# A change to a kernel

A Trainium2 kernel in raw Bass. Each change is traced through the code before it is run; then its result is given, and at the end why.

## The inputs

From the reference program:

~~~python
D_MODEL = 1024
BATCH = 1
SEQ = 512
DEPTH = 2
RG_WIDTH = D_MODEL // 2
RG_BLOCKS = 8
RG_BLOCK = RG_WIDTH // RG_BLOCKS
CONV_WIDTH = 4
RG_C = 8.0
GLA_HEADS = 4
GLA_VDIM = D_MODEL // 2
GLA_KDIM = GLA_VDIM // 2
GLA_HK = GLA_KDIM // GLA_HEADS
GLA_HV = GLA_VDIM // GLA_HEADS
GLA_LOWRANK = 16
GLA_GATE_TAU = 16.0
GLA_CHUNK = 64
EVEN_IN = 2 * RG_WIDTH + 2 * GLA_KDIM + 2 * GLA_VDIM + GLA_LOWRANK
MIX_WIDTH = RG_WIDTH + GLA_VDIM
FOX_HEADS = 16
FOX_HD = D_MODEL // FOX_HEADS
FOX_BLOCK = 128
ODD_IN = 4 * D_MODEL + FOX_HEADS
D_FF = 4 * D_MODEL
N_EVEN = (DEPTH + 1) // 2
N_ODD = DEPTH // 2
ALPHA = (2 * DEPTH) ** 0.25
BETA = (8 * DEPTH) ** -0.25
LN_EPS = 1e-5
RMS_EPS = 1e-6
HEAD_DIM = 64
ATTN_SCALE = HEAD_DIM ** -0.5
ROPE_THETA = 10000.0
Q_BLOCK = 128
NEG_INF = -1e30
NORM_EPS = 1e-6
A_HEADS = D_MODEL // (4 * HEAD_DIM)
A_KV_HEADS = max(1, A_HEADS // 2)
A_WINDOW = 128
B_HEADS = D_MODEL // (4 * HEAD_DIM)
B_KV_HEADS = 1
CMP_STRIDE = 16
SLC_LEN = 64
def setup_inputs(seed=0):
    out = dict(first_inputs(seed))
    for name, value in second_inputs(seed + 1).items():
        if name != "x":
            out[name + "_2"] = value
    return out
def setup_inputs(seed=0):
    import zlib
    import numpy as np
    out = dict(_drawn_inputs(seed))
    spreads = {}
    factors = {'ev_conv_b': 3.51,
     'ev_rg_ba': 54.325,
     'ev_rg_bx': 37.568,
     'ev_gla_w_up': 3.088,
     'ev_gla_b_up': 8.0,
     'ev_gla_norm_g': 6.621,
     'od_b_f': 37.488,
     'od_q_norm_g': 8.0,
     'od_k_norm_g': 8.0,
     'mlp_b1': 3.945,
     'mlp_b2': 2.772,
     'ada_b_2': 3.769,
     'attn_sinks_2': 8.0,
     'cmp_k_w1_2': 4.316,
     'cmp_k_w2_2': 4.387,
     'cmp_pe_k_2': 8.0,
     'cmp_pe_v_2': 8.0,
     'gdn_norm_2': 2.7}
    for name, (base, spread) in spreads.items():
        noise = np.random.default_rng([zlib.crc32(name.encode()), seed]).standard_normal(out[name].shape)
        drawn = base * np.exp(spread * noise) if base else spread * noise
        out[name] = jnp.asarray(drawn.astype(out[name].dtype))
    for name, factor in factors.items():
        out[name] = (out[name] * factor).astype(out[name].dtype)
    return out
~~~

## The kernel

This version passes the check below. Parts that the changes do not touch are left out, as marked.

~~~python
import collections
import numpy as np
import concourse.bass as bass
from concourse import mybir
from concourse.alu_op_type import AluOpType as ALU
P = 128
D = 1024
T = 512
KT = D // P
NTB = T // P
RING = 4
NSPLIT = 3
# ... lines 13 to 28 left out
N_CMP = T // 16 - 1
# ... lines 30 to 33 left out
class Columns:
    def __init__(self, items):
        self.at, self.n = {}, 0
        for name, width in items:
            self.at[name] = (self.n, width)
            self.n += width
# ... lines 40 to 109 left out
def wide_panels(w, per):
# ... lines 111 to 113 left out
    for a in range(0, KT, per):
        part = w[a:a + per].transpose(1, 0, 2).reshape(P, -1)
        out.append(np.pad(part, ((0, 0), (0, KT * P - part.shape[1]))))
    return out
def weight_panels(i):
    data = {}
    def put(w, *keys):
        panels = panels_of(np.asarray(w))
        per = len(panels) // len(keys)
        assert per * len(keys) == len(panels), keys
        for n, key in enumerate(keys):
            data[key] = list(panels[n * per:(n + 1) * per])
    def put_wide(w, per, *key):
        for n, panel in enumerate(wide_panels(np.asarray(w), per)):
# ... lines 128 to 132 left out
    def put_mlp(l):
        for half in range(2):
            a = slice(half * HALF * P, (half + 1) * HALF * P)
# ... lines 136 to 155 left out
    put(w[:, 4 * D:], ("fl",))
    for z, name in ((0, "fq"), (1, "fk"), (3, "fg")):
        put(w[:, z * D:z * D + D], *four(name, KT))
    for half in range(2):
        put_wide(w[:, 2 * D + half * 512:2 * D + half * 512 + 512], 2, "fv", half)
    put(i["od_w_out"][0], *four("fox_out", KT))
    put_mlp(1)
    for l in range(L2):
# ... lines 164 to 174 left out
        put(gu[:, 0:FF2], *[("gate", l, j) for j in range(FF2_T)])
# ... lines 176 to 182 left out
    for key in panel_keys():
# ... lines 184 to 209 left out
def panel_keys():
    def with_ada(panels, a, b):
        out, n = [], len(panels)
        for i, key in enumerate(panels):
# ... lines 214 to 222 left out
    def ffn(l):
        out = []
        for a in range(0, FF2_T, HALF):
            for j in range(a, min(a + HALF, FF2_T)):
                out += [("gate", l, j), ("gup", l, j)]
            out += [("fdown", l, a, m) for m in range(KT) for _ in range(-(-min(HALF, FF2_T - a) // KT))]
        return out
    def mixer(l):
        out = [("aq", l, 0), ("aq", l, 1), ("ak", l), ("bq", l, 0), ("bq", l, 1), ("kc", l), ("vc", l), ("ks", l)]
        out += [("tok", l, n) for n in range(3)] + [("conv", l, 0), ("conv", l, 1), ("z", l, 0)]
        out += [("conv", l, 2), ("conv", l, 3), ("conv", l, 4), ("z", l, 1), ("conv", l, 5), ("conv", l, 6), ("z", l, 2)]
        out += [("conv", l, m) for m in range(7, 12)] + [("z", l, 3)]
        return out + [("hyb_out", l, m) for m in range(KT)]
    keys = []
    for n in range(4):
        keys += [("ada", 2 * n), ("ada", 2 * n + 8), ("ada", 2 * n + 1), ("ada", 2 * n + 9), ("xr", n)]
    keys += [("q", 0), ("rg",), ("zl",), ("q", 1), ("k", 0), ("k", 1)]
# ... lines 240 to 247 stand in the diff
    return keys
class Ledger:
    def __init__(self, nc, table):
        self.nc, self.table, self.made, self.sems, self.value = nc, table, {}, {}, {}
    def sem(self, name):
        if name not in self.sems:
            self.sems[name] = self.nc.alloc_semaphore(name)
            self.value[name] = 0
        return self.sems[name]
    def step(self, name, by=1):
        sem = self.sem(name)
        self.value[name] += by
        return sem, by
    def mark(self, name, *event, by=1):
        sem = self.sem(name)
        self.value[name] += by
        self.also(name, *event)
        return sem, by
    def also(self, name, *event):
        assert event not in self.made, event
        self.made[event] = (name, self.value[name])
    def last(self, name):
        return self.sem(name), self.value[name]
    def at(self, *event):
        if not self.table:
            return self.sem("unknown"), 1
        name, value = self.table[event]
        return self.sem(name), value
def build(nc, io, table):
    ev = Ledger(nc, table)
    at, mark, step, last = ev.at, ev.mark, ev.step, ev.last
    v, s, g, pe, sp = nc.vector, nc.scalar, nc.gpsimd, nc.tensor, nc.sync
    B = [nc.alloc_psum_tensor(f"bank{k}", [P, 512], F32) for k in range(8)]
    KEYS = panel_keys()
    PANELS = {}
    for n, key in enumerate(KEYS):
        PANELS.setdefault(key, []).append(n)
# ... lines 285 to 290 left out
    UHI = sb_alias("in_high", nc.sbuf_base, [P, KT, T], F32R)
    ULO = sb("in_low", [P, KT, T], F32R)
# ... lines 293 to 297 left out
    WHI = sb("weights_high", [P, NSPLIT, KT * P], F32R)
    W2HI = sb_alias("work_3", nc.sbuf_base, [P, NSPLIT, KT * P], F32)
    WLO = sb("weights_low", [P, NSPLIT, KT * P], F32R)
    W2LO = sb_alias("work_4", nc.sbuf_base, [P, NSPLIT, KT * P], F32)
# ... lines 302 to 305 left out
    MH = sb("modulation_of_layer", [P, 48])
# ... lines 307 to 327 left out
    blk = lambda b: slice(b * P, b * P + P)
    chunk = lambda c: slice(c * 64, c * 64 + 64)
# ... lines 330 to 332 left out
    half = lambda z: slice(64 * z, 64 * z + 64)
# ... lines 334 to 336 left out
    u_split = lambda k: (UHI[:, k, :], ULO[:, k, :])
# ... lines 338 to 343 left out
    split_turn = {n: i for i, n in enumerate(split_panels)}
    ada_panels = {key[1]: n for n, key in enumerate(KEYS) if key[0] == "ada"}
    hyb_turn = lambda l: split_turn[PANELS[("hyb_out", l, 0)][0]]
    def ahead(key):
        turn = split_turn[PANELS[key][-1]]
        i = turn + NSPLIT - 1
        for l in range(L2):
            if turn < hyb_turn(l):
                i = min(i, hyb_turn(l))
        return split_panels[min(i, len(split_panels) - 1)] + 1
    XR, YR, Q, K_, GG, VT = 0, 4, 8, 10, 12, 16
    RT, IT, AT_ = 20, 24, 28
    EB, QD, KD, KE, T1, KET = 20, 22, 24, 26, 28, 30
    OG = [Q, Q + 1, K_, K_ + 1]
    vtok = lambda hp, c, hr: H[:, 12 + 2 * c + hp // 4, (hp % 4) * P + hr.start:(hp % 4) * P + hr.stop]
    ZL = TMP[0:16, 0, 0:T]
    LS = COL[:, 64:68]
    ket = H[:, KET:KET + 2, :].rearrange("p (b x) t -> p b (x t)", b=1)[:, 0, :].rearrange("p (b k) -> p b k", b=NTB)
    vt = H[:, VT:VT + 4, :]
    att = [H[:, XR + z, :] for z in range(2)]
    ST = H[:, AT_:AT_ + 4, :].rearrange("p a (c x) -> p (a c) x", c=2).rearrange("p c (m v) -> p c m v", m=2)
    kv_bank = lambda c: B[(2, 3, 6, 7)[2 * (c % 2) + c // 4]]
    kv_col = lambda c, hp: ((c // 2) % 2) * 256 + hp * P
    gla_banks = lambda hp: (B[4], B[5], B[2], B[3]) if hp == 0 else (B[6], B[7], B[4], B[5])
    NF = H[0:FOX_H, 31, :]
# ... lines 369 to 374 stand in the diff
    tok = wide(AV, 3).rearrange("p (b c) -> p b c", b=NTB)
    av, vsw, sm = (tok[:, :, n * P:n * P + P] for n in range(3))
    SMC = COL[:, 128:256]
    beta, gcol, gc, gl, bege, gle, lnq, lnk = (SMC[:, z * 16:z * 16 + 16] for z in range(8))
    ngc, brow, crow = gc, gl, lnq
    c4 = lambda ap: ap.rearrange("p (b h) -> p b h", b=NTB)
    xw = lambda ap: ap.rearrange("p (j n) -> p j n", j=16)
    hid = PT[:, 1, 0:4 * 32].rearrange("p (w m n) -> p w m n", w=2, m=2)
    kcmp, vcmp = H[:, CMP, 0:N_CMP], H[0:N_CMP, CMP, 64:128]
    GM, GF = COL[:, 96:104], COL[:, 104:112]
    UT, KDEC = 4, 8
    PMB, ATL, XM, XTM, PM, KBG, VBT, EG = range(8)
# ... lines 387 to 394 left out
    def split_tile(l, ahead_, h):
        z = (hyb_turn(l) + ahead_) % NSPLIT
# ... lines 397 to 403 left out
    out64 = lambda bank, z, b: bank[half(z), 64 * b:64 * b + 64]
# ... lines 405 to 409 left out
    def fox_items():
        items = []
        for hp in range(KT):
            q, k_ = (fox_tile(hp, z) for z in (0, 1))
            for b in reversed(range(NTB)):
                w_ = (b + 1) * P
                for e in range(2):
                    hr = slice(64 * e, 64 * e + 64)
                    items.append(dict(q=q[hr, b * P:w_], k=k_[hr, 0:w_], width=w_, out=B[6 + hp % 2][hr, b * P:w_],
# ... lines 419 to 421 left out
    def hyb_items():
        items = []
        add, mul, c0 = const("cmp_add"), const("cmp_mul"), CONST.at["band"][0]
        for hp in range(2):
            for b in range(NTB):
                lo = max(0, b - 1)
                w_ = (b + 1 - lo) * P
                for e in range(2):
                    h, hr = 2 * hp + e, slice(64 * e, 64 * e + 64)
                    items.append(dict(q=H[hr, AQ + hp, b * P:b * P + P], k=H[hr, AK2 + hp, lo * P:(b + 1) * P],
                                      mask=C[:, c0 + 2 * P - w_:c0 + 2 * P], width=w_, sink=vec2("sinks", h, h + 1),
# ... lines 433 to 435 left out
        for hp in range(2):
            for b in range(NTB):
                w_ = (b + 1) * P
                cols = slice(b * N_CMP, (b + 1) * N_CMP)
                gates = lambda n: sm[:, b, 32 + 4 * n + 2 * hp:34 + 4 * n + 2 * hp]
                causal = const("chunk_reset")[:, T - w_:T]
                halves = [(slice(64 * e, 64 * e + 64), B[5][64 * e:64 * e + 64, b * P:w_]) for e in range(2)]
                for hr, out in halves:
                    items.append(dict(q=H[hr, BQ + hp, b * P:w_], k=kcmp[hr, :], width=N_CMP, gates=gates(0), out=out,
                                      mask=add[:, cols], valid=mul[:, cols], v=[vcmp], start=True, stop=False))
                for hr, out in halves:
                    items.append(dict(q=H[hr, BQR + hp, b * P:w_], k=H[hr, KS2, 0:w_], width=w_, gates=gates(1), out=out,
                                      mask=causal, v=[vsw[:, c, 0:64] for c in range(b + 1)], start=False, stop=False))
                for hr, out in halves:
                    items.append(dict(q=H[hr, BQR + hp, b * P:w_], k=H[hr, KW2, 0:w_], width=w_, gates=gates(2), out=out,
# ... lines 451 to 471 left out
    cols_half = lambda g: slice(256 * g, 256 * g + 256)
    bank_of = {}
    B_of = lambda key: bank_of[key]
    def rope_raw(key):
        return H[:, BQ + key[2], :] if key[0] == "bq" else TMP[:, 0, 0:T]
    def hidden_ready(event, n, k, a=0):
        return (*event, a + n - 2) if k == 0 else (*event, a + n - 1) if k == n - 1 else None
    def tensor_program():
# ... lines 480 to 483 left out
        def gemm_bank(key):
            turns.append(key)
            bank_of[key] = B[len(turns) % 2]
            if len(turns) > 2:
                pe.wait_ge(*at("evicted", turns[-3]))
            return bank_of[key]
        def gemm_late(key, order, ready):
            bank, (n,) = gemm_bank(key), PANELS[key]
            z = split_turn[n] % NSPLIT
            pe.wait_ge(*at("low", n))
            for j in order:
                pe.wait_ge(*at(*ready(j)))
                cols = slice(j * P, j * P + P)
                high, low = u_split(j)
                pe.matmul(bank[:, :], WHI[:, z, cols], high, start=(j == order[0]), stop=False)
                pe.matmul(bank[:, :], WHI[:, z, cols], low, start=False, stop=False)
                ins = pe.matmul(bank[:, :], WLO[:, z, cols], high, start=False, stop=(j == order[-1]))
            ins.then_inc(*mark("panels_used", "used", n))
            ev.also("panels_used", "gemm", key)
        def gemm(key, x, ktiles=KT, ready=None):
            bank = gemm_bank(key)
            k = 0
            for n in PANELS[key]:
                z = split_turn[n] % NSPLIT
                pe.wait_ge(*at("low", n))
                for j in range(min(KT, ktiles - k)):
                    if ready is not None and ready(k) is not None:
                        pe.wait_ge(*at(*ready(k)))
                    cols = slice(j * P, j * P + P)
                    high, low = x(k)
                    pe.matmul(bank[:, :], WHI[:, z, cols], high, start=(k == 0), stop=False)
                    pe.matmul(bank[:, :], WHI[:, z, cols], low, start=False, stop=False)
                    ins = pe.matmul(bank[:, :], WLO[:, z, cols], high, start=False, stop=(k == ktiles - 1))
# ... lines 517 to 522 stand in the diff
                pe.wait_ge(*at("low", n))
            for k in range(KT + 2):
                between(k)
                for bank, n, j in zip(banks, used, (k, k - 2)):
                    if not 0 <= j < KT:
                        continue
                    if j == k:
                        pe.wait_ge(*at(*ready(k)))
                    z, cols = split_turn[n] % NSPLIT, slice(j * P, j * P + P)
                    high, low = x(j)
                    pe.matmul(bank[:, :], WHI[:, z, cols], high, start=(j == 0), stop=False)
                    pe.matmul(bank[:, :], WHI[:, z, cols], low, start=False, stop=False)
                    ins = pe.matmul(bank[:, :], WLO[:, z, cols], high, start=False, stop=(j == KT - 1))
# ... lines 536 to 543 stand in the diff
                for j in range(i * per, min(KT, (i + 1) * per)):
                    cols = slice((j - i * per) * width, (j - i * per + 1) * width)
                    for b in range(NTB):
                        out = banks[b][:, 0:width]
                        pe.matmul(out, UHI[:, j, blk(b)], WHI[:, z, cols], start=(j == 0), stop=False)
                        pe.matmul(out, UHI[:, j, blk(b)], WLO[:, z, cols], start=False, stop=False)
                        ins = pe.matmul(out, ULO[:, j, blk(b)], WHI[:, z, cols], start=False, stop=(j == KT - 1))
                ins.then_inc(*mark("panels_used", "used", n))
            ev.also("panels_used", *event)
        def gemm_four(name):
            for i in range(4):
                n, = PANELS[(name, i)]
                z = split_turn[n] % NSPLIT
                pe.wait_ge(*at("low", n))
                for j in (2 * i, 2 * i + 1):
                    pe.wait_ge(*at("u_low", j))
                    for m in range(4):
                        c = (j - 2 * i) * 512 + m * P
                        pe.matmul(B[4 + m][:, :], WHI[:, z, c:c + P], UHI[:, j, :], start=(j == 0), stop=False)
                        pe.matmul(B[4 + m][:, :], WHI[:, z, c:c + P], ULO[:, j, :], start=False, stop=False)
                        ins = pe.matmul(B[4 + m][:, :], WLO[:, z, c:c + P], UHI[:, j, :], start=False, stop=(j == KT - 1))
                ins.then_inc(*mark("panels_used", "used", n))
        def mean_of_sums(bank, event, total, tiles, ready):
            pe.wait_ge(*at("partial", *event))
            pe.matmul(bank[:, :], const("mean"), total, start=True, stop=False, skip_group_check=True)
            for z in range(2):
                pe.wait_ge(*at(*ready(KT - 2 + z)))
                ins = pe.matmul(bank[:, :], const("mean"), tiles[z], start=False, stop=z == 1, skip_group_check=True)
            ins.then_inc(*mark("tensor_means", *event, KT - 1))
        def mean_step(bank, src, k, event):
            ins = pe.matmul(bank[:, :], const("mean"), src, start=(k == 0), stop=(k == KT - 1), skip_group_check=True)
# ... lines 575 to 594 left out
        def project(key, i, ready, first=0):
            for m in range(first, KT):
                gemm(key(m), u_split, ready=ready if m == 0 else None)
# ... lines 598 to 601 left out
        def mlp(l, i):
            for half in range(2):
                if half == 0:
                    gemm_pair([("up", l, 0, 0), ("up", l, 0, 1)], u_split, lambda k: ("norm_out", "ln", i - 1, k))
                for j in range(2 if half == 0 else 0, HALF):
                    gemm(("up", l, half, j), u_split)
                for m in range(KT):
                    gemm(("down", l, half, m), h_split, HALF, ready=lambda k: hidden_ready(("up_low", l, half), HALF, k) if m == 0 else None)
                    if half and m == 4:
                        ln_shift(i)
        def even():
            gemm_four("xr")
            gemm(("q", 0), u_split)
            gemm(("zl",), u_split)
            n, = PANELS[("rg",)]
# ... lines 617 to 623 left out
            gemm(("q", 1), u_split)
            for m in range(4):
                pe.wait_ge(*at("rg_gate", 0, m))
                ins = pe.matmul(B[2 + m][:, :], w[:, 4 + m, :], H[:, XR + m, :], start=True, stop=True)
                if m == 3:
                    ins.then_inc(*mark("panels_used", "used", n))
                    ev.also("panels_used", "rg_sum", 1, m)
                else:
                    ins.then_inc(*mark("tensor_even", "rg_sum", 1, m))
            gemm(("k", 0), u_split)
            gemm(("k", 1), u_split)
            pe.wait_ge(*at("rg_gate", 1, 3))
            pe.wait_ge(*at("evicted", ("xr", 3)))
            gemm_tok(("v",), 4, 2, 512, ("v",), B[4:8])
            for m in range(2):
# ... lines 639 to 642 left out
                gemm(("yr", m), u_split)
            gemm(("yr", 2), u_split)
            gemm(("yr", 3), u_split)
# ... lines 646 to 652 left out
            gemm(("gg", 0), u_split)
# ... lines 654 to 671 left out
            gemm(("gg", 1), u_split)
            gemm(("gg", 2), u_split)
            def gla_out(hp):
                if hp:
                    pe.wait_ge(*at("gla_intra", 0, 1))
                banks = gla_banks(hp)
                for e in range(2):
                    h = 2 * hp + e
                    for b in range(NTB):
                        for z in range(2):
                            o = 64 * z
                            pe.matmul(banks[z][:, e * 256 + b * 64:e * 256 + b * 64 + 64], vt[o:o + 64, b, h * P:h * P + P],
                                      att[e][o:o + 64, b * P + hp * 64:b * P + hp * 64 + 64], start=True, stop=True)
                for c in range(8):
                    for e in range(2):
                        ho = 64 * e
                        ins = pe.matmul(banks[2 + e][:, chunk(c)], ST[ho:ho + 64, c, hp, :],
# ... lines 689 to 692 left out
            gemm(("gg", 3), u_split)
# ... lines 694 to 700 left out
        def paired_attention(name, items, probs, turn_banks, slots, begin, fill, out_free):
            n = len(items) // 2
            for d in range(slots):
                if d < n:
# ... lines 705 to 708 left out
                    for z in range(2):
                        it, w = items[2 * d + z], items[2 * d + z]["width"]
# ... lines 711 to 713 left out
                if 2 <= d <= n + 1:
                    out_free(d - 2)
                    pair = [(items[i], PT[0:min(P, items[i]["width"]), i % 2, :]) for i in (2 * d - 4, 2 * d - 3)]
# ... lines 717 to 724 left out
                for z in range(2):
                    if z:
                        fill(d, 1)
                    if 1 <= d <= n:
                        i = 2 * d - 2 + z
                        w, bank = items[i]["width"], turn_banks[i % len(turn_banks)]
                        pe.wait_ge(*at(*name, "probs", i))
                        if i >= len(turn_banks):
                            pe.wait_ge(*at(*name, "turned", i - len(turn_banks)))
                        for c in range(0, w, P):
                            cw = min(P, w - c)
                            ins = pe.transpose(bank[0:cw, c:c + P], probs[i % 4][:, c:c + cw], ident)
                        ins.then_inc(*mark("tensor_attention", *name, "turns", i))
        def fox():
            gemm(("fl",), u_split, ready=lambda k: ("norm_out", "ln", 1, k))
            gemm_tok(("fv", 0), 4, 2, 512, ("fv", 0), B[4:8])
            def norm(hp, z):
                bank = gemm_bank(("fnorm", hp, z))
# ... lines 743 to 765 stand in the diff
                    if d == 0:
                        pe.wait_ge(*at("fv_out", 1, NTB - 1))
                    if d >= 8:
                        pe.wait_ge(*at("fox_mix", d // 4 - 2))
            paired_attention(("fox",), fox_items(), FOX_PROBS, [B[4], B[5]], FOX_SLOTS, begin, fill, out_free)
        def hybrid(l):
            ropes = [("aq", l, 0), ("aq", l, 1), ("ak", l), ("bq", l, 0), ("bq", l, 1), ("ks", l)]
            def turn(i):
                if i:
                    pe.wait_ge(*at("rope_sin", ropes[i - 1]))
                pe.wait_ge(*at("rope_in", ropes[i]))
                ins = pe.matmul(B[2][:, :], const("rot"), rope_raw(ropes[i]), start=True, stop=True)
# ... lines 778 to 798 left out
            conv = lambda m: gemm(("conv", l, m), u_split)
            z = lambda m: gemm(("z", l, m), u_split)
            gemm_pair(ropes[0:2], u_split, lambda k: ("norm_out", "mix", l, k))
            turn(0)
            for i in range(2, 5):
                gemm(ropes[i], u_split)
                turn(i - 1)
            gemm(("kc", l), u_split)
            turn(4)
            gemm(("vc", l), u_split)
            gemm(("ks", l), u_split)
            gemm_tok(("tok", l), 3, 3, N_TOK, ("tok", l), B[4:8])
# ... lines 811 to 867 left out
            for m in range(1, KT):
                gemm(("hyb_out", l, m), u_split)
            mean_square(("hyb", l))
            for a in range(0, FF2_T, HALF):
                tiles = min(HALF, FF2_T - a)
                for j in range(a, a + tiles):
                    if j == 0:
                        gemm_pair([("gate", l, 0), ("gup", l, 0)], u_split, lambda k: ("norm_out", "ffn", l, k))
                    else:
                        gemm(("gate", l, j), u_split)
                        gemm(("gup", l, j), u_split)
                for m in range(KT):
                    gemm(("fdown", l, a, m), h_split, tiles,
# ... lines 881 to 884 left out
        def attention_and_delta(l):
# ... lines 886 to 888 left out
            def fill(d, part):
                if (d, part) in STEPS:
                    delta_step(l, *STEPS[d, part])
                for h in NORM_HEADS.get((d, part), ()):
# ... lines 893 to 899 left out
        def delta_step(l, name, *which):
# ... lines 901 to 911 left out
            elif name == "tok":
# ... lines 913 to 916 left out
                for bank, src in ((ga(h), 4 + h), (gb_(h), 8 + h)):
                    for b in range(NTB):
                        ins = pe.transpose(bank[:, blk(b)], H[:, src, blk(b)], ident)
                ins.then_inc(*mark("tensor_gdn", "gdn_tok", l, h))
            elif name == "kk":
# ... lines 922 to 925 left out
                for bank, src in ((ga(h), 4 + h), (gb_(h), h)):
                    for b in range(NTB):
                        for z in range(2):
                            ins = pe.matmul(out64(bank, z, b), H[:, 4 + h, chunk(2 * b + z)], H[:, src, chunk(2 * b + z)],
                                            start=True, stop=True)
                ins.then_inc(*mark("tensor_gdn", "gdn_kk", l, h))
            elif name == "xt":
# ... lines 933 to 941 left out
            elif name == "p":
# ... lines 943 to 955 left out
            elif name == "q":
# ... lines 957 to 966 left out
            elif name == "last":
# ... lines 968 to 975 left out
            elif name == "uw":
# ... lines 977 to 994 left out
            elif name == "scan":
# ... lines 996 to 1008 left out
            elif name == "kv":
# ... lines 1010 to 1023 left out
        gemm_pair([("even_out", 0), ("even_out", 1)], u_split, lambda k: ("even_low", k),
# ... lines 1025 to 1039 left out
    def vector_program():
        prepared = 0
        def low(n):
            z = split_turn[n] % NSPLIT
            v.wait_ge(*at("high", n))
            v.tensor_tensor(WLO[:, z, :], ring[:, n % RING, :], WHI[:, z, :].bitcast(F32),
                            ALU.subtract).then_inc(*mark("weights_low", "low", n))
# ... lines 1047 to 1053 left out
        def prepare(upto):
            nonlocal prepared
            while prepared < upto:
                n = prepared
                prepared += 1
                if KEYS[n][0] == "ada":
                    modulation(n, KEYS[n][1])
                elif n in split_turn:
                    low(n)
# ... lines 1063 to 1075 left out
        def partial_sum(sem, total, tiles, m, event):
            if 1 <= m <= KT - 3:
                if ev.value.get(sem):
# ... lines 1079 to 1090 left out
        def gated(key, m, gcol_, event):
            prepare(ahead(key))
            v.wait_ge(*at("gemm", key))
            v.scalar_tensor_tensor(X[:, m, :], B_of(key)[:, :], gcol_[:, m:m + 1], X[:, m, :], ALU.mult,
                                   ALU.add).then_inc(*mark("residual", "evicted", key))
            ev.also("residual", *event)
# ... lines 1097 to 1101 left out
        def ln_shift(i, m, alpha):
# ... lines 1103 to 1116 left out
            elif m in (5, 6):
# ... lines 1118 to 1164 left out
        def norm_split(event, gain, shift, root, ready=None):
# ... lines 1166 to 1169 left out
            for k in range(KT):
                if ready is not None:
                    v.wait_ge(*at(*ready, k))
                v.scalar_tensor_tensor(H[:, STAGE + k, :], X[:, k, :], gain(k), root, ALU.mult, ALU.mult).then_inc(
# ... lines 1174 to 1181 left out
        def input_low(k, src, high, event):
            v.wait_ge(*at(*high))
            v.tensor_tensor(ULO[:, k, :], src, UHI[:, k, :].bitcast(F32), ALU.subtract).then_inc(
                *mark("vector_norm", *event))
        def hidden_low(at_, tmp, high, event):
            v.wait_ge(*at(*high))
# ... lines 1188 to 1337 left out
        def paired_attention(name, items, probs, turn_banks, slots, bias, fill, end):
            n, sem = len(items) // 2, "vector_attention"
            for d in range(slots):
                c = 8 * (d % 4)
                if d < n:
                    for z in range(2):
                        i = 2 * d + z
                        it, w = items[i], items[i]["width"]
# ... lines 1346 to 1352 left out
                if d < n:
# ... lines 1354 to 1365 left out
                    for z in range(2):
                        i, t1 = 2 * d + z, COL[:, c + 2 + z:c + 3 + z]
                        it, p = items[i], probs[i % 4][:, 0:items[i]["width"]]
# ... lines 1369 to 1374 left out
                if 1 <= d <= n:
                    i = 2 * d - 1
                    w, bank = items[i]["width"], turn_banks[i % len(turn_banks)]
                    rows, cols = min(P, w), P * -(-w // P)
                    v.wait_ge(*at(*name, "turns", i))
                    v.tensor_copy(PT[0:rows, 1, 0:cols], bank[0:rows, 0:cols]).then_inc(*mark(sem, *name, "turned", i))
                if d >= 2:
                    end(d - 2)
        def fox():
            sem = "vector_fox"
            z, tmp = TMP[0:FOX_H, 0, 0:T], TMP[0:FOX_H, 1, 0:T]
            prepare(ahead(("fl",)))
            softplus_neg(sem, H[0:FOX_H, 30, :], z, tmp, "fl")
            v.tensor_tensor_scan(NF, const("ones", FOX_H)[:, 0:1].broadcast_to([FOX_H, T]), H[0:FOX_H, 30, :], 0.0,
                                 ALU.mult, ALU.add).then_inc(*mark(sem, "forget"))
            v.tensor_scalar(QG, vec1("fox_qg"), 0.125, None, ALU.mult).then_inc(*step(sem))
            v.wait_ge(*last(sem))
            def normed(hp, z):
                dst = fox_tile(hp, z)
                v.wait_ge(*at("fox_rms", hp, z))
                v.scalar_tensor_tensor(dst, dst, QG if z == 0 else vec1("fox_kg"), H[:, 9, :], ALU.mult,
# ... lines 1396 to 1406 stand in the diff
                v.wait_ge(*at("bias_landed", 2 * hp + e))
                v.tensor_tensor(part, part, const("causal"), ALU.add).then_inc(*step("vector_attention"))
                v.wait_ge(*last("vector_attention"))
# ... lines 1410 to 1419 stand in the diff
            def end(d):
                if d % 4 == 3:
                    hp = d // 4
                    v.wait_ge(*at("fox", "product", d))
                    v.wait_ge(*at("fox_gate", hp))
                    v.tensor_tensor(M[:, hp, :], B[6 + hp % 2][:, :], fox_tile(hp, 2), ALU.mult).then_inc(
                        *mark(sem, "fox_mix", hp))
            paired_attention(("fox",), fox_items(), FOX_PROBS, [B[4], B[5]], FOX_SLOTS, bias, fill, end)
            for k in (KT - 2, KT - 1):
                input_low(k, M[:, k, :], ("fox_high", k), ("fox_low", k))
        def hybrid(l):
            sem = "vector_hybrid"
# ... lines 1432 to 1439 left out
            def rope(key, dst):
                prepare(ahead(key))
                v.wait_ge(*at("rope_turn", key))
                if ev.value.get(sem):
# ... lines 1444 to 1513 left out
            gate = MH[:, 16:24]
            for m in range(KT):
                gated(("hyb_out", l, m), m, gate, ("x_new", "hyb", l, m))
                square_sum(("hyb", l), m - 1)
            rms_norm(("ffn", l), GF, MH[:, 24:32])
            gate = MH[:, 40:48]
            for a in range(0, FF2_T, HALF):
                tiles = min(HALF, FF2_T - a)
                for j in range(a, a + tiles):
                    tmp = TMP[:, j % 2, 0:T]
                    prepare(ahead(("gup", l, j)))
                    v.wait_ge(*at("evicted", ("gate", l, j)))
                    v.wait_ge(*at("gemm", ("gup", l, j)))
                    v.tensor_tensor(tmp, B_of(("gup", l, j))[:, :], tmp, ALU.mult).then_inc(
                        *mark("vector_mlp", "evicted", ("gup", l, j)))
                    hidden_low(j - a, tmp, ("gup_high", l, j), ("gup_low", l, j))
                for m in range(KT):
                    v.wait_ge(*last("residual"))
                    gated(("fdown", l, a, m), m, gate, ("x_new", "ffn", l, a, m))
                    if a + HALF >= FF2_T:
                        square_sum(("ffn", l), m - 1)
        def attention_and_delta(l):
            def fill(d, part):
                if d == 0:
                    delta_columns(l, part)
                if (d, part) in STEPS:
                    delta_step(l, *STEPS[d, part])
                if (d, part) == (HYB_SLOTS - 2, 0):
                    gated_half(l, 1)
                if d == HYB_SLOTS - 1:
                    for h in (2 * part, 2 * part + 1):
# ... lines 1545 to 1547 left out
                    for h in (2 * part, 2 * part + 1):
# ... lines 1549 to 1556 left out
        def delta_columns(l, part):
            sem = "vector_gdn"
            if part == 0:
# ... lines 1560 to 1573 left out
        def delta_step(l, name, *which):
# ... lines 1575 to 1594 left out
            elif name == "tok":
# ... lines 1596 to 1601 left out
            elif name == "kk":
# ... lines 1603 to 1608 left out
                else:
# ... lines 1610 to 1614 left out
                    ev.also(sem, "gdn_xtm", l, h - 1)
                    inner(e, h)
            elif name == "xt":
                level(which[0], 1)
            elif name == "p":
# ... lines 1620 to 1627 left out
            elif name == "q":
# ... lines 1629 to 1634 left out
            elif name == "last":
# ... lines 1636 to 1639 left out
            elif name == "uw":
# ... lines 1641 to 1643 left out
            elif name == "scan":
# ... lines 1645 to 1657 left out
            elif name == "kv":
# ... lines 1659 to 1672 left out
        for n in range(4):
# ... lines 1674 to 1679 left out
            prepare(PANELS[("xr", n)][0] + 1)
# ... lines 1681 to 1698 left out
    def scalar_program():
        prepared = 0
        def high(n):
            i = split_turn[n]
            s.wait_ge(landed[n % RING], 16 * (n // RING + 1))
            if i >= NSPLIT:
                s.wait_ge(*at("used", split_panels[i - NSPLIT]))
            s.activation(WHI[:, i % NSPLIT, :], ring[:, n % RING, :], ACT.Copy).then_inc(*mark("weights_high", "high", n))
        def prepare(upto):
            nonlocal prepared
            while prepared < upto:
                n = prepared
                prepared += 1
                if n in split_turn:
                    high(n)
        def evict(key, dst, func=ACT.Copy, view=lambda z: z, **kw):
            prepare(ahead(key))
            s.wait_ge(*at("gemm", key))
            s.activation(dst, view(B_of(key)[:, :]), func, **kw).then_inc(*mark("scalar_evict", "evicted", key))
        def evict_blocks(gemm_event, last_panel, banks, dst, width, event):
            prepare(ahead(last_panel))
            s.wait_ge(*at(*gemm_event))
            for b in range(NTB):
                s.activation(dst(b), banks[b][:, 0:width], ACT.Copy).then_inc(*mark("scalar_evict", *event, b))
# ... lines 1723 to 1734 left out
        def inv_sqrt(sem, bank, eps, out, event, scale=1.0, key=None):
            s.activation(out, bank[:, :], ACT.Ln, bias=EPS[eps], scale=scale).then_inc(
# ... lines 1737 to 1739 left out
        def residual(key, m, gcol_, bias, before):
            prepare(ahead(key))
            s.wait_ge(*at("gemm", key))
# ... lines 1743 to 1745 left out
            if bias is None:
                s.activation(tmp, B_of(key)[:, :], ACT.Copy, scale=gcol_[:, m:m + 1]).then_inc(
                    *mark("scalar_evict", "evicted", key))
            else:
                s.activation(tmp, B_of(key)[:, :], ACT.Identity, scale=gcol_[:, m:m + 1], bias=bias[:, m:m + 1]).then_inc(
# ... lines 1751 to 1822 left out
        def even():
# ... lines 1824 to 1826 left out
            s.wait_ge(*at("used", PANELS[("xr", 3)][0]))
# ... lines 1828 to 1897 left out
            def root(h):
                s.wait_ge(*at("gla_norm", h))
                inv_sqrt(sem, B[2 + h], 1e-6, H[:, IT + h, :], ("gla_rms", h), scale=1.0 / P)
# ... lines 1901 to 1907 left out
            root(0)
            square(1)
            root(1)
            for h in range(4):
                input_high(4 + h, M[:, 4 + h, :], ("gla_mix", h), ("even_high", 4 + h))
                if h < 2:
                    root(2 + h)
        def paired_attention(name, items, probs, turn_banks, slots, fill, end):
            n, sem = len(items) // 2, "scalar_attention"
            for d in range(slots):
                c = 8 * (d % 4)
                if d < n:
                    for z in range(2):
                        i = 2 * d + z
                        p, nm = probs[i % 4][:, 0:items[i]["width"]], COL[:, c + z:c + z + 1]
# ... lines 1923 to 1929 left out
                if 1 <= d <= n:
                    i = 2 * d - 2
                    w, bank = items[i]["width"], turn_banks[i % len(turn_banks)]
                    rows, cols = min(P, w), P * -(-w // P)
                    s.wait_ge(*at(*name, "turns", i))
                    s.activation(PT[0:rows, 0, 0:cols], bank[0:rows, 0:cols], ACT.Copy).then_inc(*mark(sem, *name, "turned", i))
# ... lines 1936 to 1938 left out
        def fox():
# ... lines 1940 to 1942 left out
            evict(("fl",), z, ACT.Identity, view=lambda b: b[0:FOX_H, :], bias=vec1("fox_bf", rows=FOX_H))
            s.wait_ge(*at("evicted", ("fl",)))
            softplus(sem, z, tmp, "fl")
            evict_blocks(("fv", 0), ("fv", 0, 3), B[4:8], lambda b: H[:, 12 + 2 * b, :], 512, ("fv_out", 0))
            def raw(hp, z):
                key, tile = ("fk" if z else "fq", hp), fox_tile(hp, z)
                evict(key, tile)
                s.wait_ge(*at("evicted", key))
                s.activation(H[:, 8 + 2 * z, :], tile, ACT.Square).then_inc(*mark(sem, "fox_square", hp, z))
            def root(hp, z):
                s.wait_ge(*at("fox_mean", hp, z))
                if z:
                    s.wait_ge(*at("fox_q", hp))
                elif hp:
                    s.wait_ge(*at("fox_k", hp - 1))
                inv_sqrt(sem, B_of(("fnorm", hp, z)), 1e-6, H[:, 9, :], ("fox_rms", hp, z), key=("fnorm", hp, z))
            def gate(hp):
                gt = fox_tile(hp, 2)
                if hp > 1:
                    s.wait_ge(*at("fox_mix", hp - 2))
                evict(("fg", hp), gt, ACT.Exp, scale=-1.0)
                s.wait_ge(*at("evicted", ("fg", hp)))
                s.activation(gt, gt, ACT.Ln, bias=1.0).then_inc(*step(sem))
# ... lines 1966 to 1987 stand in the diff
            for k in (KT - 2, KT - 1):
                input_high(k, M[:, k, :], ("fox_mix", k), ("fox_high", k))
        def hybrid(l):
            sem = "scalar_hybrid"
            if l:
                s.wait_ge(*at("gdn_mix", l - 1, 3))
            if l == 0:
                s.wait_ge(*at("gla_cum", 1))
                s.dma_start(const("chunk_reset"), io["causal"]).then_inc(*mark("causal_landed", "causal", by=16))
            s.dma_start(V2[:, :], io["vec2"][l]).then_inc(*mark("vectors_landed", "vec2", l, by=16))
            s.wait_ge(*at("vec2", l))
            s.wait_ge(*at("mods_hyb", l))
            rms_norm(("mix", l), ("in", 0) if l == 0 else ("ffn", l - 1), MH[:, 0:8])
            def rope(key, scale, before):
# ... lines 2002 to 2004 left out
                ev.also("scalar_evict", "rope_in", key)
# ... lines 2006 to 2038 left out
            for name, dst in (("kc", KC), ("vc", VC)):
                key = (name, l)
                prepare(ahead(key))
                s.wait_ge(*at("gemm", key))
                s.activation(M[0:64, dst, :], B_of(key)[0:64, :], ACT.Copy).then_inc(*step("scalar_evict"))
                s.wait_ge(*at("cmp_edge", name, l))
                s.activation(M[64:P, dst, 0:T - 1], B_of(key)[64:P, 1:T], ACT.Copy).then_inc(
# ... lines 2046 to 2111 left out
            for a in range(0, FF2_T, HALF):
                tiles = min(HALF, FF2_T - a)
                for j in range(a, a + tiles):
# ... lines 2115 to 2117 left out
                    evict(("gate", l, j), tmp, ACT.Silu)
# ... lines 2119 to 2127 left out
        def attention_and_delta(l):
            def fill(d, part):
                if (d, part) == (0, 0):
# ... lines 2131 to 2135 left out
                if (d, part) in STEPS:
                    delta_step(l, *STEPS[d, part])
                for h in NORM_HEADS.get((d, part), ()):
                    s.wait_ge(*at("gdn_norm", l, h))
                    inv_sqrt("scalar_gdn", norm_bank(h), 1e-6, ulo(4 + h), ("gdn_rms", l, h), scale=1.0 / P)
                for h in {(HYB_SLOTS - 1, 0): (0, 1), (HYB_SLOTS - 1, 1): (2, 3)}.get((d, part), ()):
# ... lines 2142 to 2148 left out
        def delta_step(l, name, *which):
# ... lines 2150 to 2157 left out
            elif name == "tok":
# ... lines 2159 to 2161 left out
                for dst, bank, scale in ((gw(e, VBT), gb_(h), beta), (H[:, KDEC + h, :], ga(h), gle)):
                    if scale is gle:
                        s.wait_ge(*at("gdn_kbg", l, h))
                    for b in range(NTB):
                        ins = s.activation(dst[:, blk(b)], bank[:, blk(b)], ACT.Copy, scale=c4(scale)[:, b, h:h + 1])
                        ins.then_inc(*(mark(sem, "gdn_kdec", l, h) if scale is gle and b == NTB - 1 else step(sem)))
            elif name == "xt":
# ... lines 2169 to 2171 left out
            elif name == "p":
# ... lines 2173 to 2176 left out
            elif name == "uw":
# ... lines 2178 to 2184 left out
            elif name == "scan":
# ... lines 2186 to 2188 left out
            elif name == "kv":
# ... lines 2190 to 2193 left out
                if c in (3, 7):
                    cols = cols_half(c // 4)
                    s.wait_ge(*last(sem))
                    s.activation(U[:, 4:8, cols], M[:, 4:8, cols], ACT.Square).then_inc(*mark(sem, "gdn_square", l, c // 4))
# ... lines 2198 to 2206 left out
        for n in range(4):
            prepare(PANELS[("xr", n)][0] + 1)
# ... lines 2209 to 2244 left out
    def sync_program():
        for n, key in enumerate(KEYS):
# ... lines 2247 to 2253 left out
            if n >= RING:
# ... lines 2255 to 2257 left out
                elif before[0] == "rg":
                    sp.wait_ge(*at("used", n - RING))
                else:
                    sp.wait_ge(*at("low", n - RING))
# ... lines 2262 to 2267 left out
    return ev.made
# ... lines 2269 to 2295 left out
~~~

## The check

Each version is built for the chip and then run in the instruction-level simulator with its race detector on. The run must end, and the outputs must be finite and agree with the reference within bounds. A version can fail by a data race, a semaphore race, a deadlock, NaN or inf, wrong values, a read of memory that it has not written, or a refusal by the build. The simulator fills memory that was never written with NaN and refuses most reads of bytes that still belong to an earlier tile.

## Change 1, to the kernel above

~~~diff
--- before.py
+++ after.py
@@ -240,8 +240,9 @@
     keys += with_ada([("v", n) for n in range(4)] + [(n, m) for n in ("yr", "gg") for m in range(4)], 16, 24)
     keys += with_ada([("even_out", m) for m in range(KT)], 24, 40)
     keys += with_ada(mlp(0), 40, 96)
-    keys += [("fl",)] + [("fv", 0, n) for n in range(4)] + [("fq", 0)] + [("fv", 1, n) for n in range(4)]
-    keys += [("fk", 0), ("fg", 0)] + [(n, hp) for hp in range(1, KT) for n in ("fq", "fk", "fg")]
+    keys += [("fl",)] + [("fv", 0, n) for n in range(4)] + [("fq", 0), ("fk", 0)] + [("fv", 1, n) for n in range(4)]
+    for hp in range(KT):
+        keys += [("fq", hp + 1), ("fk", hp + 1), ("fg", hp)] if hp < KT - 1 else [("fg", hp)]
     keys += [("fox_out", m) for m in range(KT)]
     keys += with_ada(mlp(1), 96, 160)
     keys += mixer(0) + with_ada(ffn(0), 160, 192) + mixer(1) + ffn(1)
@@ -369,6 +370,7 @@
     QG = COL[:, 80:81]
     fox_tile = lambda hp, z: H[:, 4 * (hp % 2) + z, :]
     fox_bias = lambda hd: H[:, 20 + hd % 4, :]
+    FOX_FILL = ((("fq", 0, 0, 7),), (("fq", 0, 7, 8), ("fk", 0, 0, 4)), (("fk", 0, 4, 8),), (("fg", -1, 0, 8),))
     FOX_PROBS = [PB[:, 0, :], PB[:, 1, :], PB[:, 2, :], H[:, 24, :]]
     AK, KC, VC, KSW, XK = 4, 5, 6, 7, 30
     AQ, BQ, BQR, AV, VSW, SM, CMP, KS2, KW2, AK2 = 16, 18, 20, 22, 23, 24, 25, 26, 27, 28
@@ -517,6 +519,21 @@
                     k += 1
                 ins.then_inc(*mark("panels_used", "used", n))
             ev.also("panels_used", "gemm", key)
+        def gemm_some(key, a, b):
+            bank = gemm_bank(key) if a == 0 else B_of(key)
+            n, = PANELS[key]
+            z = split_turn[n] % NSPLIT
+            if a == 0:
+                pe.wait_ge(*at("low", n))
+            for j in range(a, b):
+                cols = slice(j * P, j * P + P)
+                high, low = u_split(j)
+                pe.matmul(bank[:, :], WHI[:, z, cols], high, start=(j == 0), stop=False)
+                pe.matmul(bank[:, :], WHI[:, z, cols], low, start=False, stop=False)
+                ins = pe.matmul(bank[:, :], WLO[:, z, cols], high, start=False, stop=(j == KT - 1))
+            if b == KT:
+                ins.then_inc(*mark("panels_used", "used", n))
+                ev.also("panels_used", "gemm", key)
         def gemm_pair(keys, x, ready, between=lambda k: None):
             banks, used = [gemm_bank(key) for key in keys], [PANELS[key][0] for key in keys]
             for n in used:
@@ -536,8 +553,9 @@
                     if j == KT - 1:
                         ins.then_inc(*mark("panels_used", "used", n))
                         ev.also("panels_used", "gemm", keys[used.index(n)])
-        def gemm_tok(name, panels, per, width, event, banks):
+        def gemm_tok(name, panels, per, width, event, banks, between=lambda i: None):
             for i in range(panels):
+                between(i)
                 n, = PANELS[(*name, i)]
                 z = split_turn[n] % NSPLIT
                 pe.wait_ge(*at("low", n))
@@ -743,23 +761,25 @@
                 pe.wait_ge(*at("fox_square", hp, z))
                 ins = pe.matmul(bank[:, :], const("mean64"), H[:, 8 + 2 * z, :], start=True, stop=True)
                 ins.then_inc(*mark("tensor_fox", "fox_mean", hp, z))
+            def first_norms(i):
+                if i == 2:
+                    norm(0, 0)
+                    norm(0, 1)
             gemm(("fq", 0), u_split)
+            gemm(("fk", 0), u_split)
             pe.wait_ge(*at("fv_out", 0, NTB - 1))
-            gemm_tok(("fv", 1), 4, 2, 512, ("fv", 1), B[4:8])
-            norm(0, 0)
-            gemm(("fk", 0), u_split)
-            gemm(("fg", 0), u_split)
-            norm(0, 1)
+            gemm_tok(("fv", 1), 4, 2, 512, ("fv", 1), B[4:8], first_norms)
             def begin(d):
                 if d % 4 == 0:
                     pe.wait_ge(*at("fox_k", d // 4))
             def fill(d, part):
                 hp, r = d // 4 + 1, d % 4
-                if hp >= KT:
-                    return
-                if part == 0 and r < 3:
-                    gemm((("fq", "fk", "fg")[r], hp), u_split)
-                if part == 1 and r in (1, 2):
+                if part == 0 and hp < KT:
+                    for name, of, a, b in FOX_FILL[r]:
+                        gemm_some((name, hp + of), a, b)
+                if part == 0 and hp == KT:
+                    gemm_some(("fg", KT - 1), 2 * r, 2 * r + 2)
+                if part == 1 and r in (1, 2) and hp < KT:
                     norm(hp, r - 1)
             def out_free(d):
                 if d % 4 == 0:
@@ -1396,11 +1416,11 @@
                                        ALU.mult).then_inc(*mark(sem, "fox_q" if z == 0 else "fox_k", hp))
             prepare(ahead(("fv", 0, 3)))
             prepare(ahead(("fq", 0)))
+            prepare(ahead(("fk", 0)))
+            prepare(ahead(("fv", 1, 1)))
+            normed(0, 0)
+            normed(0, 1)
             prepare(ahead(("fv", 1, 3)))
-            normed(0, 0)
-            prepare(ahead(("fk", 0)))
-            prepare(ahead(("fg", 0)))
-            normed(0, 1)
             def bias(i):
                 hp, b, e = i // 8, NTB - 1 - (i % 8) // 2, i % 2
                 part = fox_bias(2 * hp + e)[:, blk(b)]
@@ -1410,10 +1430,12 @@
             def fill(d, part):
                 hp, r = d // 4 + 1, d % 4
                 if hp < KT:
-                    if part == 0 and r < 3:
-                        prepare(ahead((("fq", "fk", "fg")[r], hp)))
+                    if part == 0 and r != 2:
+                        prepare(ahead((("fq", hp), ("fk", hp), None, ("fg", hp - 1))[r]))
                     if part == 1 and r in (1, 2):
                         normed(hp, r - 1)
+                elif part == 0 and r == 0:
+                    prepare(ahead(("fg", KT - 1)))
                 elif hp == KT and part == 1 and r < 3:
                     for k in (2 * r, 2 * r + 1):
                         input_low(k, M[:, k, :], ("fox_high", k), ("fox_low", k))
@@ -1966,22 +1988,29 @@
                 s.wait_ge(*last(sem))
                 s.activation(gt, gt, ACT.Exp, scale=-1.0).then_inc(*mark(sem, "fox_gate", hp))
             raw(0, 0)
+            raw(0, 1)
+            prepare(ahead(("fv", 1, 1)))
+            root(0, 0)
+            root(0, 1)
             evict_blocks(("fv", 1), ("fv", 1, 3), B[4:8], lambda b: H[:, 13 + 2 * b, :], 512, ("fv_out", 1))
-            root(0, 0)
-            raw(0, 1)
-            gate(0)
-            root(0, 1)
             def fill(d, part):
                 hp, r = d // 4 + 1, d % 4
+                if part == 0 and r == 3 and hp <= KT:
+                    gate(hp - 1)
                 if hp < KT:
                     if part == 0:
-                        if r < 2:
-                            raw(hp, r)
+                        if r == 0:
+                            prepare(ahead(("fq", hp)))
+                        elif r == 1:
+                            raw(hp, 0)
+                            prepare(ahead(("fk", hp)))
                         elif r == 2:
-                            gate(hp)
+                            raw(hp, 1)
                     elif r in (1, 2):
                         root(hp, r - 1)
                 elif hp == KT and part == 0 and r < 3:
+                    if r == 0:
+                        prepare(ahead(("fg", KT - 1)))
                     for k in (2 * r, 2 * r + 1):
                         input_high(k, M[:, k, :], ("fox_mix", k), ("fox_high", k))
             paired_attention(("fox",), fox_items(), FOX_PROBS, [B[4], B[5]], FOX_SLOTS, fill, lambda d: None)
~~~

### Trace

1. Hunks in order.
 - `panel_keys`: the order becomes fl, fv0×4, fq0, fk0, fv1×4, then fq(h+1), fk(h+1), fg(h), with fg7 last.
 - `FOX_FILL`: a table of (name, offset, a, b) pieces.
 - `gemm_some`: part of a GEMM over k-tiles a..b in `B[0]`/`B[1]`, reading UHI/ULO and a weight slot.
 - `gemm_tok`: gains a `between` hook.
 - PE `fox`: fk0 moves before fv1, the two first norms fall between fv1 panels 1 and 2, and the fills use pieces.
 - Vector `fox`: prepare order and fills. Scalar `fox`: raw/root/gate order, and gate(h) moves to slot 4h+3.

2. Panel order against use. Take turns relative to fl=0: fv0 1–4, fq0 5, fk0 6, fv1 7–10, fq1 11, fk1 12, fg0 13, fq2 14, and so on to fg6 31, fg7 32, fox_out0 33. PE slot 0 does fq1 tiles 0–6. Slot 1 does fq1 tile 7 and fk1 0–3, slot 2 does fk1 4–7, and slot 3 does fg0. Slots 24–27 do fq7, fk7, fg6. Slots 28–31 do fg7 in twos. Every k-tile of every panel is taken exactly once, in key order, with `start=(j == 0)` and `stop=(j == KT - 1)`.

3. Banks while a group is open. Turns run fl, fq0, fk0, fnorm00, fnorm01, fq1, fk1, fnorm10, fnorm11, fg0, fq2. Does fnorm10, issued while fk1 is half done, hit fk1's bank? Banks alternate, so fnorm10 takes fq1's bank, and `pe.wait_ge(*at("evicted", turns[-3]))` names fq1. Scalar evicts fq1 in slot 1 part 0, before PE's part 1 needs it. fnorm11 waits for fk1, finished in slot 2 part 0. fg0 waits for fnorm10, fq2 for fnorm11, fk2 for fg0. At the end fg7 waits for fnorm71. The Trainium skill's PSUM page says one group's first matmul clears bits over its whole bank; here each open group has its bank alone.

4. Start-up deadlock? Scalar `raw(0, 1)` prepares turn 8, which needs used 5 (fq0): issued. `prepare(ahead(("fv", 1, 1)))` reaches turn 10, needing used 7, the first fv1 panel, which precedes the norms. Vector prepares the same range before `normed(0, 0)`. PE needs low 7 and 8 before the norms, both available. `root(0, 0)` gets fox_mean, `root(0, 1)` gets fox_q from `normed(0, 0)`. PE then does turns 9 and 10, and scalar's evict_blocks prepares 12, needing used 9. No cycle.

5. Steady state, hp=1, f=11. Slot 0: both engines prepare 13, needing used 10. Slot 1: scalar waits for fq1, then prepares 14, needing used 11. Slot 3: gate prepares 15, needing used 12, and waits for fg0; PE needs low 13, ready since slot 0. At slot 28 `prepare(ahead(("fg", KT - 1)))` reaches 34, needing used 31, finished in slot 27. PE's fg7 needs low 32, prepared at slot 25. Progress holds.

6. SBUF tiles. `raw(hp, 0)` overwrites the q tile of hp−2; it waits for gemm fq(hp), which PE issues after those scores, and matmuls complete in order. H[8] and H[10] are rewritten after the preceding root waited for its fox_mean. H[9] is guarded by fox_q and fox_k. `gate(h)` waits for fox_mix(h−2) and precedes vector's `end(4h+3)` in slot 4h+5. These close.

7. First transposes into B[4]. Formerly `raw(0, 1)` waited for its own evict after the fv1 eviction, so every later chain covered `fv_out 1`. Now evict_blocks of fv1 comes last, and the explicit `fv_out` wait is in `out_free(0)`, called at slot 2. Slot 1's transpose of item 0 goes to B[4] after only `at(*name, "probs", i)`. That event descends from scalar work issued after the eviction, and the ScalarE queue is strict FIFO; whether that covers completion under a different semaphore is not settled by the printed lines. B[5] is covered, since fill(1, 1) first waits for the eviction of fq1. This stays a lesser doubt.

8. The tail, where fg7 now runs in slots 28–31. PE: `gemm_some(("fg", KT - 1), 2 * r, 2 * r + 2)` reads UHI/ULO tiles 0,1 in slot 28, 2,3 in slot 29, 4,5 in slot 30, 6,7 in slot 31. Scalar in the same slots: `input_high(k, M[:, k, :], ("fox_mix", k), ...)` for k = 2r, 2r+1 puts the attention result into the same UHI tiles as input for fox_out. Formerly fg7 ended in slot 26 and `gate(7)` had waited for it, so all tiles were free. What orders the new overwrite after the read?

9. Waits on the scalar side at slot 28. fox_mix(0) and fox_mix(1) were marked around slots 5 and 9, long past. `prepare(ahead(("fg", KT - 1)))` waits at most for used 31, that is fg6. The gemm event of fg7 is awaited only by `gate(7)` in slot 31, because `gemm_some` increments only `if b == KT`. So no wait names the pieces; any order must come through the attention chain.

10. That chain. Scalar's exp of slot 28 depends on the scores of slot 28. In PE's paired_attention, `for d in range(slots):` is followed at once by `if d < n:` and the score loop inside that condition, so an unconditional `fill(d, 0)` stands after the scores; its line is left out. On that placement, scores(28) say nothing about the fg7 piece. The turns of slot 28 come after the piece, and scalar meets them in the `1 <= d <= n` block. Scalar's `fill(d, 0)` is also left out: it may stand after the exps, ahead of that block, or after the block, where the wait for `"turns"` would order the write. The two-part layout suggests part 0 before it and part 1 after.

11. On that likely layout, slot 28 runs: PE issues scores(28); vector and scalar finish the softmax; scalar writes UHI[:, 0, :] with nothing after fg7's first six matmuls awaited. PE may still be held there, if the fill follows the products, by those. Slots 29 and 30 repeat it for tiles 2–5. Vector's `input_low` writes ULO after `fox_high`, inheriting the same missing order unless its own turned wait for the odd item lies before it. Tiles 6 and 7 come after the loop, behind `gate(7)`, and are safe.

12. Operand legality: `gemm_some` uses the same slices as `gemm`, and no space changes in any memory.

13. Weighing. Panels, banks and progress hold. The foremost fault is the overwrite of UHI tiles 0–5 against fg7's split reads, with no direct wait; it becomes harmless only if scalar's hidden part-0 fill follows its wait for turns. The B[4] reuse at slot 1 is weaker, though it would be met earlier. Either would be reported as unordered accesses, so a data race is the forecast, with real uncertainty from the omitted fill lines.

Verdict before the run: it fails with a data race (chance of passing: 36 in 100).

### Result

The version failed with a data race.

~~~text
RaceCondition: Single-core race (core 0)
WRITE(in_high_49) without proper synchronization with prior op READ(in_high_49) which is PE instruction #3515, but this WRITE is only synchronized with PE instructions through #3512.
Prior Instruction I-4126 :  PE Matmult out=[dt.float32@bank0_set:[[512, 128], [1, 512]]] in=[dt.float32r@in_high_49_set:[[4096, 128], [1, 512]], dt.float32r@weights_low_set+2048:[[3072, 128], [1, 128]]] start_tensor_calc=False stop_tensor_calc=False tile_size=(128, 128) tile_position=(0, 0) 
Current Instruction I-21315 : ACT Activation wait:S[vector_fox]>=10 out=[dt.float32r@in_high_49_set:[[4096, 128], [1, 512]]] in=[dt.float32@mixer_out_set:[[4096, 128], [1, 512]], 0, 1, 0] func=ActivationFunctionType.Copy  update:S[scalar_norm]++1
~~~

## Trying a fix

Steps 8 to 11 found this fault. The prior read, PE #3515, is fg7's `WLO` matmul on tile 0; the ACT write is `input_high(0, ...)`, whose printed wait, `vector_fox` at 10, is its attention result's. ACT is ordered only after PE #3512. Each early piece needs its own completion event.

~~~diff
--- before.py
+++ after.py
@@ -535,4 +535,5 @@
                 ins.then_inc(*mark("panels_used", "used", n))
                 ev.also("panels_used", "gemm", key)
+            return ins
         def gemm_pair(keys, x, ready, between=lambda k: None):
             banks, used = [gemm_bank(key) for key in keys], [PANELS[key][0] for key in keys]
@@ -779,5 +780,7 @@
                         gemm_some((name, hp + of), a, b)
                 if part == 0 and hp == KT:
-                    gemm_some(("fg", KT - 1), 2 * r, 2 * r + 2)
+                    ins = gemm_some(("fg", KT - 1), 2 * r, 2 * r + 2)
+                    if r < 3:
+                        ins.then_inc(*mark("tensor_fox", "fg_read", r))
                 if part == 1 and r in (1, 2) and hp < KT:
                     norm(hp, r - 1)
@@ -2012,4 +2015,5 @@
                     if r == 0:
                         prepare(ahead(("fg", KT - 1)))
+                    s.wait_ge(*at("fg_read", r))
                     for k in (2 * r, 2 * r + 1):
                         input_high(k, M[:, k, :], ("fox_mix", k), ("fox_high", k))
~~~

Scalar now writes tiles 2r and 2r+1 only after the piece that read them; vector inherits this through `fox_high`, and `gate(7)` covers tiles 6 and 7. No cycle is apparent: low 32 is prepared by slot 25 and fnorm71 is evicted in slot 26. The new increments follow all fox_mean events on PE's in-order semaphore. Left-out lines and a later hidden race remain the risk. Chance of passing: 86 in 100.

The patched version passed the check.

The run confirms that a completion event per early piece closes the reported race; it was not run on a chip. The patch cures the fault and keeps the split product in slots 28 to 31. It gives up only the freedom of scalar's `input_high` to start before the piece of its slot has been read. Moving those overwrites behind `gate(7)` in slot 31 would be another mend, with more order. Vector's `input_low` calls would have to move with them: left in slot 28, they would wait for a `fox_high` that scalar reaches only in slot 31, while scalar's slots before that need vector's later work. That mend was not run.

## Why change 1 failed

The deciding rule is the one that the Trainium skill's architecture page gives: engines run independently, and only semaphores order them. In the kernel before change 1, fg7 finished in slot 26 and `gate(7)` waited for it there, ahead of any overwrite.

On a chip. It could read overwritten input; how often is not run.

The trace in hindsight. Steps 8 to 11 reached the real cause, and the forecast of a data race held.

Step 10 rested on unprinted `fill(d, 0)` lines and took the likely placement, after the scores on the tensor engine and before the turns wait on the scalar engine. The failing run agrees with it.

Step 7 left the first transposes into `B[4]` open against the `fv1` eviction. The patched version has the same code there and passed, so the check found no unordered access; through which wait is not printed. Step 11's concern for ULO is closed, because vector's `input_low` waits for `fox_high`, which now follows `fg_read`.

To carry over. When a matmul group is split and moved later, check every overwrite of its inputs that the old position finished ahead of. A completion event on the last piece alone does not protect inputs overwritten between pieces.
